# A change to a kernel

A Trainium2 kernel in raw Bass. Each change is traced through the code before it is run; then its result is given, and at the end why.

## The inputs

From the reference program:

~~~python
D_MODEL = 1024
BATCH = 1
SEQ = 512
DEPTH = 1
DEC_BATCH = 8
DEC_SEQ = 1
PAST_LEN = 1024
PAGE_SIZE = 128
LRU_WIDTH = D_MODEL // 2
LRU_BLOCKS = 8
LRU_BLOCK = LRU_WIDTH // LRU_BLOCKS
CONV_WIDTH = 4
LRU_C = 8.0
N_HEADS = 8
N_KV_HEADS = 2
HEAD_DIM = 64
Q_PER_KV = N_HEADS // N_KV_HEADS
ATTN_WIDTH = N_HEADS * HEAD_DIM
KV_WIDTH = N_KV_HEADS * HEAD_DIM
WINDOW = 128
BLOCK = 128
MIX_WIDTH = LRU_WIDTH + ATTN_WIDTH
IN_WIDTH = 2 * LRU_WIDTH + ATTN_WIDTH + 2 * KV_WIDTH
SPLITS = (LRU_WIDTH, 2 * LRU_WIDTH, 2 * LRU_WIDTH + ATTN_WIDTH, 2 * LRU_WIDTH + ATTN_WIDTH + KV_WIDTH)
N_GROUPS = 4
EXPERTS_PER_GROUP = 8
N_EXPERTS = N_GROUPS * EXPERTS_PER_GROUP
TOP_K = 2
D_EXPERT = D_MODEL // 4
DEEPNORM_ALPHA = (2.0 * DEPTH) ** 0.25
DEEPNORM_BETA = (8.0 * DEPTH) ** -0.25
LN_EPS = 1e-5
RMS_EPS = 1e-6
kernel_name = 'hymba_rglru_swa_sink_hier_moe_deepnorm_step'
~~~

The reference program's inputs, by name, type and shape:

~~~text
x_prompt: float32 [1, 512, 1024]
x_sample: float32 [8, 1, 1024]
c_prompt: float32 [1, 1024]
c_sample: float32 [8, 1024]
state_conv: float32 [1, 8, 3, 512]
state_h: float32 [1, 8, 512]
cache_k: float32 [1, 8, 128, 2, 64]
cache_v: float32 [1, 8, 128, 2, 64]
w_ada: float32 [1, 1024, 6144]
b_ada: float32 [1, 6144]
w_in: float32 [1, 1024, 1792]
conv_w: float32 [1, 4, 512]
conv_b: float32 [1, 512]
w_rg_a: float32 [1, 8, 64, 64]
b_rg_a: float32 [1, 8, 64]
w_rg_x: float32 [1, 8, 64, 64]
b_rg_x: float32 [1, 8, 64]
lru_lambda: float32 [1, 512]
sinks: float32 [1, 8]
g_lru: float32 [1, 512]
g_attn: float32 [1, 512]
w_out: float32 [1, 1024, 1024]
ln1_g: float32 [1, 1024]
ln1_b: float32 [1, 1024]
w_group: float32 [1, 1024, 4]
b_group: float32 [1, 4]
w_router: float32 [1, 4, 1024, 8]
b_router: float32 [1, 4, 8]
w_gate: float32 [1, 32, 1024, 256]
w_up: float32 [1, 32, 1024, 256]
w_down: float32 [1, 32, 256, 1024]
ln2_g: float32 [1, 1024]
ln2_b: float32 [1, 1024]
~~~

## The kernel

This version passes the check below. Parts that the changes do not touch are left out, as marked.

~~~python
import concourse.bass as bass
from concourse import mybir
from contextlib import ExitStack
F32 = mybir.dt.float32
BF16 = mybir.dt.bfloat16
I32 = mybir.dt.int32
U32 = mybir.dt.uint32
ALU = mybir.AluOpType
ACT = mybir.ActivationFunctionType
AX = mybir.AxisListType
P = 128
D = 1024
KD = D // P
T = 512
NS = 8
NT = T + NS
TT = T // P
HALF = 256
NC = NS + 1
W = 512
FW = W // P
INW = 1792
CW = 4
LB = 64
NH, NKV, HD = 8, 2, 64
G = NH // NKV
WIN = 128
NG, EPG, NE = 4, 8, 32
DE = 256
CAP = 64
NPAIR = NE // 2
MAXSTEP = (2 * NT + (CAP - 1) * NPAIR) // CAP
RING = 4
AHEAD = RING - 1
TURNS = (MAXSTEP + RING - 1) // RING
MINTURNS = NPAIR // RING
NSTEP = RING * TURNS + RING
ALPHA = 2.0 ** 0.25
LN_EPS = 1e-5
RMS_EPS = 1e-6
SCALE = HD ** -0.5
NEG = -1e30
NOWHERE = 1 << 20
CONV = T + CW - 1 + NS * CW
XC = CONV - (CW - 1)
S0 = T + CW - 1
XH = XC // 2
def build(nc, A, O):
    ctx = ExitStack()
    with ctx:
# ... lines 51 to 57 left out
        def place(name, shape, off, dt=F32):
            return nc.alloc_sbuf_tensor_at(name, shape, dt, offset=off)
        def row(name, shape, region, off, dt=F32):
            return place(name, shape, at[region] + off, dt)
        def small(name, shape, dt=F32):
            n = 1
            for s in shape[1:]:
                n *= s
            n *= 2 if dt == BF16 else 4
            t = place(name, shape, small_at[0], dt)
            small_at[0] += (n + 31) // 32 * 32
            assert small_at[0] <= nc.sbuf_usable_end, small_at
            return t
        late_at = [27648]
        def late(name, shape, dt=F32):
            n = 4
            for d in shape[1:]:
                n *= d
            t = row(name, shape, "w", late_at[0], dt)
            late_at[0] += (n + 31) // 32 * 32
            assert late_at[0] <= size["w"]
            return t
        x_tok = row("x_tok", [P, TT + 1, D], "x", 0)
        hT = row("hT", [P, KD, NT], "h", 0)
        yT = row("yT", [P, 2 * FW, NT], "y", 0)
        xb = row("xb", [P, 2, CONV], "w", 0)
        xc = row("xc", [P, 3, XC], "w", 4384)
# ... lines 85 to 93 left out
        X = row("X", [P, RING, D], "w", 0)
        XT = row("XT", [P, 2, KD, P], "w", 16384)
# ... lines 96 to 102 left out
        ps = row("ps", [P, 2, WIN + 1], "m", 12320)
        psT = row("psT", [P, 2, P], "m", 13376)
        qz = row("qz", [P, NS, 32], "m", 14400)
        pnd = row("pnd", [NS, 2, P], "m", 15424)
        pnm = row("pnm", [P, 2, NS], "m", 16448)
        knv = row("knv", [NS, 2, P], "m", 16512)
        klast = row("klast", [P, P], "m", 17536)
        tails = row("tails", [20, FW, P], "m", 18048)
        mod = row("mod", [P, 5, D], "m", 0)
        sq = row("sq", [P, 2 * FW, NT], "h", 0)
        smod = row("smod", [NS, 4, D], "h", 0)
        ada = row("ada", [P, 4, 2048], "r", 0)
        first = [ada[:, j, :] for j in range(4)] + [row(f"ada_w{j}", [P, 2048], "w", 8192 * j)[:, :] for j in range(2)] + [
            row(f"ada_m{j}", [P, 2048], "m", 8192 * j)[:, :] for j in range(2)]
        win = row("win", [P, 3, KD, 256], "r", 32768)
        crow = row("crow", [NC, D], "r", 57344)
        csil = row("csil", [NC, D], "r", 61440)
        fill = row("fill", [P, 2 * NSTEP], "r", 65536, I32)
        prm = row("prm", [40, P], "r", 66784)
# ... lines 122 to 126 left out
        mT = row("mT", [P, 2, KD, NC], "r", 97472)
        qT = row("qT", [P, FW, NT], "r", 71744)
        kTz = row("kTz", [P, NKV, 2, T], "r", 57344)
        vtok = row("vtok", [P, TT, P], "r", 65536)
        kvT = row("kvT", [P, 2, NT], "r", 67584)
        PT = row("PT", [P, 2, NKV, G * P], "r", 80064)
# ... lines 133 to 138 left out
        LGT = row("LGT", [NG + NE, NT], "r", 90112)
        rs = row("rs", [P, 264], "r", 96448)
        gb = row("gb", [P, D], "r", 67584)
        EXW = 2 * KD * DE + 2 * D
        GU = 2 * KD * DE
        SETS = 3
# ... lines 145 to 147 left out
        yout = row("yout", [P, 2, D], "w", 0)
        ident = small("ident", [P, P])
        mask = small("mask", [P, 2, P])
        tri = small("tri", [P, P], BF16)
        ones_bf = small("ones_bf", [P, P], BF16)
        ones = small("ones", [P, 32])
        iota_e = small("iota_e", [P, NE])
        iota_i = small("iota_i", [P, NE], I32)
        pair_id = small("pair_id", [P, TT + 1, 2, 2], I32)
        bsel = small("bsel", [P, 2, NS])
        par = small("par", [P, 40])
        stT = small("stT", [P, FW, 32])
        sp4 = small("sp4", [P, 2, FW])
        spt = small("spt", [P, 6, FW])
        tail_in = small("tail_in", [P, FW, 20])
        sinks8 = small("sinks8", [P, 2, NH])
        sink_s = small("sink_s", [P, 2])
        mx = small("mx", [P, 2, NH])
        nb = small("nb", [P, 2, NH])
        es = small("es", [P, 2, NH])
        sums = small("sums", [P, 2, NH])
# ... lines 169 to 191 left out
        LG = row("LG", [P, TT + 1, NG + NE], "y", 11776)
# ... lines 193 to 208 left out
        B = [ctx.enter_context(nc.psum_tensor(f"B{i}", [P, 512], F32)) for i in range(8)]
        m_dram = nc.dram_tensor("m_dram", (NC, 6, D), F32).ap()
        h_dram = nc.dram_tensor("h_dram", (NT, D), F32).ap()
        x1_dram = nc.dram_tensor("x1_dram", (NT, D), F32).ap()
        y_dram = nc.dram_tensor("y_dram", (2 * NT, D), F32).ap()
        table = nc.dram_tensor("table", (2 * NSTEP * CAP, 2), I32).ap()
        def sem(name):
            return ctx.enter_context(nc.semaphore(name))
# ... lines 217 to 237 left out
        snb_ready, sexp_done, sP_ready, sPT_ps, sPT_ready, sO_ps, sO_stored = (sem(n) for n in (
            "snb_ready", "sexp_done", "sP_ready", "sPT_ps", "sPT_ready", "sO_ps", "sO_stored"))
        S_ps, S_masked, nb_ready, exp_done, rden_ready, P_ready, Pv_ready = (sem(n) for n in (
            "S_ps", "S_masked", "nb_ready", "exp_done", "rden_ready", "P_ready", "Pv_ready"))
        PT_ps, PT_ready, O_ps, O_stored = (sem(n) for n in ("PT_ps", "PT_ready", "O_ps", "O_stored"))
        sq_ready, ss_sum_ps, ms_ready, rs_ready, rT_ready = (sem(n) for n in (
            "sq_ready", "ss_sum_ps", "ms_ready", "rs_ready", "rT_ready"))
        yg_ready, L_ps, A_ps, L_ready, A_used = (sem(n) for n in (
            "yg_ready", "L_ps", "A_ps", "L_ready", "A_used"))
# ... lines 247 to 264 left out
        ORDER = [0, 8, 1, 9, 2, 10, 3, 11, 12, 13, 4, 5, 6, 7]
        WCH = [0, 4, 1, 5, 6, 2, 3]
        GELU_AT, K_AT = 10, 8
        LAST = [max(q for q in range(len(ORDER)) if ORDER[q] // 2 == c) for c in WCH]
        HALVES = [(0, HALF), (HALF, NT - HALF)]
        TILES = [(t, P) for t in range(TT)] + [(TT, NS)]
        MIX = [(i, t, P if t < TT else NS) for i, t in enumerate([*range(TT - 1), TT, TT - 1])]
        block = ctx.enter_context(nc.Block())
        def pair_rows(ap):
            return ap.rearrange("(p k) n -> p k n", k=KD)
# ... lines 275 to 278 left out
        def _(sp):
# ... lines 280 to 301 left out
            def load_expert(e, p, q, parts=(True, True)):
                got = w_in[p % SETS]
                to = wex[p % SETS]
                if isinstance(e, int):
                    g, u_, d = (w[e].rearrange("p k f -> p (k f)") for w in (wg_d, wu_d, wd_d))
                else:
                    g, u_, d = (w[bass.ds(e, 1)].rearrange("a p k f -> p (a k f)") for w in (wg_d, wu_d, wd_d))
                if parts[0]:
                    sp.dma_start(to[:, q, 0:KD * DE], g).then_inc(got, 16)
                    sp.dma_start(to[:, q, KD * DE:GU], u_).then_inc(got, 16)
                if parts[1]:
                    sp.dma_start(to[:, q, GU:EXW], d).then_inc(down_in[p % SETS], 16)
            md = m_dram.rearrange("i a n -> i (a n)")
            def store_modulation(r, rows_):
                sp.wait_ge(m_ready, 2 * r)
                for g in range(4):
                    c0 = r * 2048 + g * 512
                    sp.dma_start(md[:, c0:c0 + 512], rows_[32 * g:32 * g + NC, :]).then_inc(m_stored, 16)
# ... lines 320 to 326 left out
            store_modulation(2, m_sb2)
            sp.wait_ge(sO_stored, 2)
            sp.wait_ge(state_done, 16 * 8)
            sp.wait_ge(cache_done, 16 * 3)
            sp.wait_ge(m_stored, 16 * 8)
            for n, i in enumerate((2, 4, 3)):
                sp.dma_start(mod[:, n, :], m_dram[NS:NC, i, :].broadcast_to((P, D))).then_inc(mod_in, 16)
            sp.dma_start(mod[:, 3, :], A["ln1_g"].broadcast_to((P, D))).then_inc(mod_in, 16)
            sp.dma_start(mod[:, 4, :], A["ln1_b"].broadcast_to((P, D))).then_inc(mod_in, 16)
            sp.wait_ge(ada_used, 24)
            sp.wait_ge(win_ps, 2 * len(ORDER))
            for q in range(2):
                load_expert(q, 0, q)
            sp.wait_ge(ss_sum_ps, 1)
            for n, i in enumerate((2, 4, 3)):
                sp.dma_start(smod[:, n, :], m_dram[0:NS, i, :]).then_inc(smod_in, 16)
            sp.wait_ge(O_stored, 2 * TT)
            sp.dma_start(wr[:, :, 0:NG], pair_rows(A["w_group"][0])).then_inc(wr_in, 16)
            for g in range(NG):
# ... lines 346 to 362 left out
            for n, a in ((3, "ln2_g"), (4, "ln2_b")):
                sp.dma_start(mod[:, n, :], A[a].broadcast_to((P, D))).then_inc(lnp_in, 16)
            sp.wait_ge(steps_ready, 1)
            def load_pair(i, j):
                last_step = sp.value_load(pend_i[0:1, bass.ds(SETS * i + (j - SETS), 1)], min_val=1, max_val=MAXSTEP)
                for half, done in enumerate((gu_ps, y_ps)):
                    sp.wait_ge(done, last_step)
                    for q in range(2):
                        load_expert(2 * SETS * i + (2 * j + q), j, q, (half == 0, half == 1))
# ... lines 372 to 377 left out
            sp.wait_ge(y_ps, last_step)
            sp.dma_start(mod[:, 0, :], m_dram[NS:NC, 5, :].broadcast_to((P, D))).then_inc(lnp_in, 16)
            sp.dma_start(smod[:, 3, :], m_dram[0:NS, 5, :]).then_inc(lnp_in, 16)
            sp.dma_start(x_tok[:, 0:TT, :], x1_dram[0:T, :].rearrange("(t p) d -> p t d", p=P)).then_inc(lnp_in, 16)
# ... lines 382 to 394 left out
        def _(pool):
            steps = [0]
            def link(ins):
                steps[0] += 1
                ins.then_inc(pool_step, 1)
                pool.wait_ge(pool_step, steps[0])
            def step(ins):
                steps[0] += 1
                ins.then_inc(pool_step, 1)
# ... lines 404 to 433 left out
            for j in range(4):
                pool.dma_start(b_row[32 * j:32 * j + NC, :, :],
                               A["b_ada"].rearrange("a (r j n) -> a r j n", r=3, j=4)[:, 0:2, j, :].broadcast_to((NC, 2, 512))).then_inc(brow_in, 16)
            wa = A["w_ada"][0].rearrange("(p k) n -> p k n", k=KD)
            for j in range(KD, 3 * KD - 4):
# ... lines 439 to 450 left out
            def late_bias_and_states():
                pool.wait_ge(win_ps, 2 * len(ORDER))
                link(pool.memset(b_row2[:, :], 0.0))
                for j in range(4):
                    pool.dma_start(b_row2[32 * j:32 * j + NC, :],
                                   A["b_ada"].rearrange("a (r j n) -> a r j n", r=3, j=4)[:, 2, j, :].broadcast_to((NC, 512))).then_inc(brow_in, 16)
                pool.wait_ge(vt_ready, 4)
                rows_ = tails[:, :, :].rearrange("r f p -> r (f p)")
# ... lines 459 to 499 left out
            def counted(*values):
                values = [v if isinstance(v, int) else pool.to_reg(v) for v in values]
                pool.wait_ge(tab_init, 16)
                return values if len(values) > 1 else values[0]
            def gather(j, s, n):
                pool.tensor_copy(gidx[:, j:j + 1], idx_all[:, bass.ds(s, 1), 0]).then_inc(idx_ready, 1)
                pool.wait_ge(idx_ready, counted(n + 1))
                pool.indirect_dma_start(X[:, j, :], None, h_dram[:, :],
                                        bass.IndirectOffsetOnAxis(ap=gidx[:, j:j + 1], axis=0),
                                        bounds_check=NT - 1, oob_is_err=False).then_inc(X_in[j], 16)
            def scatter(j, s):
                outputs = counted(s + 1)
                pool.wait_ge(y_v, outputs)
                pool.wait_ge(y_a, outputs)
                pool.tensor_copy(sidx[:, j:j + 1], idx_all[:, bass.ds(s, 1), 1]).then_inc(idx_ready, 1)
                pool.wait_ge(idx_ready, counted(AHEAD + 2 * s + 2))
                pool.indirect_dma_start(y_dram[:, :], bass.IndirectOffsetOnAxis(ap=sidx[:, j:j + 1], axis=0),
                                        yo[:, j, :], None, bounds_check=2 * NT - 1,
                                        oob_is_err=False).then_inc(y_out[j], 16)
            def turn(i, peeled):
                for j in range(RING):
                    s = RING * i + j
                    if not (peeled and j == 0):
                        pool.wait_ge(XT_ps, counted(2 * s))
                    gather((j + AHEAD) % RING, s + AHEAD, AHEAD + 2 * s)
                    scatter(j, s)
# ... lines 526 to 549 left out
        def _(act):
            steps = [0]
            def link(ins):
                steps[0] += 1
                ins.then_inc(act_step, 1)
                act.wait_ge(act_step, steps[0])
# ... lines 556 to 563 left out
            act.dma_start(stt_in[24:32, :], A["state_h"][0]).then_inc(small_in, 16)
            act.dma_start(sinks8[:, 0, :], A["sinks"].broadcast_to((P, NH))).then_inc(small_in, 16)
            act.wait_ge(consts, 1)
            for j in range(4):
# ... lines 568 to 593 left out
            def copy_cached_keys():
                for n in range(2):
                    act.wait_ge(kcT_ps, n + 1)
                    act.activation(kbT[:, 4 * n:4 * n + 4, 0:WIN], B[6 + n][:, :].rearrange("p (b w) -> p b w", w=WIN),
                                   ACT.Copy).then_inc(kcT_ready, 1)
            def sample_exponentials():
                act.wait_ge(snb_ready, 1)
                for n in range(2):
                    act.activation(sv[:, 3, n:n + 1], sink_s[:, 0:1], ACT.Exp, bias=sv[:, 2, n:n + 1]).then_inc(sexp_done, 1)
                for n in range(2):
                    act.activation(ps[:, n, :], ps[:, n, :], ACT.Exp, scale=SCALE, bias=sv[:, 2, n:n + 1],
                                   accum_out=sv[:, 4, n:n + 1]).then_inc(sexp_done, 1)
            for q, f in enumerate(ORDER):
                b0 = (q % 2) * 2
                if q < K_AT and q % 2 == 0:
                    act.wait_ge(win_ps, 2 * q + 1)
                    if f >= 2:
                        act.wait_ge(xc_ready, f - 1)
                    act.activation(xb[:, f % 2, CW - 1:CW - 1 + HALF], B[b0][:, 0:HALF], ACT.Copy).then_inc(zin_ready, 1)
                    act.wait_ge(win_ps, 2 * q + 2)
                    act.activation(xb[:, f % 2, CW - 1 + HALF:CW - 1 + T], B[b0 + 1][:, 0:T - HALF], ACT.Copy).then_inc(zin_ready, 1)
                    act.activation(xb[:, f % 2, S0 + CW - 1:CONV:CW], B[b0 + 1][:, T - HALF:NT - HALF], ACT.Copy).then_inc(zin_ready, 1)
                elif q < K_AT:
                    for h, (c0, cn) in enumerate(HALVES):
                        act.wait_ge(win_ps, 2 * q + h + 1)
                        act.activation(qT[:, f - 8, c0:c0 + cn], B[b0 + h][:, 0:cn], ACT.Copy).then_inc(q_ready, 1)
                elif q < GELU_AT:
                    if q == K_AT:
                        act.wait_ge(kz_zero, 2)
                        act.wait_ge(tab_init, 16)
                    for h, (c0, cn) in enumerate(HALVES):
                        act.wait_ge(win_ps, 2 * q + h + 1)
                        if q == K_AT:
                            cp = min(cn, T - c0)
                            for kv in range(NKV):
                                for half in range(2):
                                    act.activation(kTz[64 * half:64 * half + 64, kv, half, c0:c0 + cp],
                                                   B[b0 + h][64 * kv:64 * kv + 64, 0:cp], ACT.Copy)
                        act.activation(kvT[:, q - K_AT, c0:c0 + cn], B[b0 + h][:, 0:cn], ACT.Copy).then_inc(kv_ready, 1)
                else:
# ... lines 634 to 645 left out
            for f in range(FW):
                act.activation(sq[:, f, :], yT[:, f, :], ACT.Square).then_inc(sq_ready, 1)
            def exps(b):
                keys = slice(0, 2 * P) if b else slice(P, 2 * P)
                act.wait_ge(nb_ready, 2 * (b + 1))
                act.activation(es[:, b % 2, :], es[:, b % 2, :], ACT.Exp).then_inc(exp_done, 1)
                for h in range(NH):
                    act.activation(Pm[b % 3][:, h, keys], Pm[b % 3][:, h, keys], ACT.Exp, scale=SCALE,
                                   bias=nb[:, b % 2, h:h + 1], accum_out=sums[:, b % 2, h:h + 1]).then_inc(exp_done, 1)
            def pt_count(b):
                return 0 if b == 0 else 2 + 4 * (b - 1)
            def evacuate_PT(b):
                first = pt_count(b)
                kbs = (0, 1) if b else (1,)
                for n, (kb, kv) in enumerate((kb, kv) for kv in range(NKV) for kb in kbs):
                    act.wait_ge(PT_ps, first + n + 1)
                    if b and n == 0:
                        act.wait_ge(O_ps, b)
                    act.activation(PT[:, kb, kv, :], B[4 + n % 2][:, :], ACT.Copy).then_inc(PT_ready, 1)
            for b in range(TT + 1):
                if b < TT:
                    exps(b)
                if b >= 1:
                    evacuate_PT(b - 1)
            act.wait_ge(sO_stored, 2)
            act.wait_ge(O_stored, 2 * TT)
            for f in range(FW, 2 * FW):
                act.activation(sq[:, f, :], yT[:, f, :], ACT.Square).then_inc(sq_ready, 1)
            act.wait_ge(ms_ready, 1)
            act.activation(rs[:, :], rs[:, :], ACT.Sqrt).then_inc(rs_ready, 1)
            def mixer_out(i, t, n):
                act.wait_ge(L_ps, i + 1)
                if i >= 2:
                    act.wait_ge(h2_ready, i - 1)
                for c in range(2):
                    src = B[c][:, :] if t < TT else B[7][32 * c:32 * c + n, :]
                    act.activation(u[0:n, i % 2, c * 512:(c + 1) * 512], src, ACT.Copy, scale=rT[0:n, t, 0:1]).then_inc(L_ready, 1)
            def xhat(i, t, n):
                act.wait_ge(var_ready, i + 1)
                act.activation(st1[0:n, 1:2], st1[0:n, 0:1], ACT.Sqrt).then_inc(std_ready, 1)
                act.wait_ge(norm_ready, i + 1)
                act.activation(x_tok[0:n, t, :], u[0:n, i % 2, :], ACT.Identity, scale=st1[0:n, 2:3],
                               bias=st1[0:n, 3:4]).then_inc(xhat_ready, 1)
            def copy_h2T(i, t, n):
                act.wait_ge(h2T_ps, 2 * i + 2)
                act.activation(h2T[:, 4:8, t * P:t * P + n], B[5][:, :].rearrange("p (k m) -> p k m", m=P)[:, :, 0:n], ACT.Copy).then_inc(h2T_a, 1)
# ... lines 692 to 703 left out
            def copy_XT(s, n):
                act.wait_ge(XT_ps, 2 * n + 2)
                act.activation(XT[:, s % 2, 4:8, :], B[1][:, :].rearrange("p (k m) -> p k m", m=P), ACT.Copy).then_inc(XT_a, 1)
            def turn(i, peeled):
                for j in range(RING):
                    n = RING * i + j
                    act.wait_ge(gu_ps, n + 1)
                    act.activation(silu_g[:, :], B[2 + j % 2][:, 0:DE], ACT.Silu).then_inc(silu_done, 1)
                    act.wait_ge(zT_ps, n + 1)
                    act.activation(zT[:, :, :], B[4][:, 0:2 * P].rearrange("p (k m) -> p k m", m=P), ACT.Copy).then_inc(zT_ready, 1)
                    copy_XT(j + 1, n + 1)
                    act.wait_ge(y_ps, n + 1)
                    if not peeled:
                        act.wait_ge(y_out[j], 16 * i)
                    act.activation(yo[:, j, 512:D], B[6][:, :], ACT.Copy).then_inc(y_a, 1)
# ... lines 719 to 726 left out
            def xhat2(t, n):
                act.wait_ge(var_ready, TT + 2 + t)
                act.activation(st1[0:n, 1:2], st1[0:n, 0:1], ACT.Sqrt).then_inc(std_ready, 1)
                act.wait_ge(norm_ready, TT + 2 + t)
                act.activation(yy[0:n, t, 0, :], yy[0:n, t, 0, :], ACT.Identity, scale=st1[0:n, 2:3],
                               bias=st1[0:n, 3:4]).then_inc(xhat_ready, 1)
# ... lines 733 to 735 left out
        def _(dve):
            steps = [0]
            def link(ins):
                steps[0] += 1
                ins.then_inc(dve_step, 1)
                dve.wait_ge(dve_step, steps[0])
            def step(ins):
                steps[0] += 1
                ins.then_inc(dve_step, 1)
            def settle():
                dve.wait_ge(dve_step, steps[0])
            dve.wait_ge(cT_ps, 1)
# ... lines 748 to 754 left out
            dve.wait_ge(small_ps, 1)
            dve.tensor_copy(par[:, :], B[5][:, 0:40]).then_inc(small_ready, 1)
            dve.tensor_copy(stT[:, :, :], B[5][:, 64:64 + FW * 32].rearrange("p (f c) -> p f c", c=32)).then_inc(small_ready, 1)
            dve.wait_ge(small_ready, 2)
# ... lines 759 to 780 left out
            def modulation(r):
                dve.wait_ge(ada_used, KD * (r + 1))
                if r != 1:
                    dve.wait_ge(brow_in, 16 * (4 if r == 0 else 8))
                bank, bias, to = (B[7], b_row2, m_sb2) if r == 2 else (B[4], b_row[:, r, :], m_sb[:, r, :])
                link(dve.tensor_tensor(to[:, :], bank[:, :], bias[:, :], ALU.add))
                plus = {0: (64, 128), 1: (0, 64), 2: (0, 128)}[r]
                for p0 in range(plus[0], plus[1], 64):
                    dve.tensor_scalar(to[p0:p0 + 64, :], to[p0:p0 + 64, :], 1.0, None, ALU.add).then_inc(m_ready, 1)
# ... lines 790 to 826 left out
            def lru(f):
# ... lines 828 to 838 left out
                link(dve.tensor_tensor(yT[:, f, T:NT], yT[:, f, T:NT], ti[:, S0:XC:CW], ALU.add))
                dve.tensor_copy(tail_in[:, f, 11:20], yT[:, f, T - 1:NT]).then_inc(lru_done, 1)
            conv(0)
            for f in range(1, FW):
# ... lines 843 to 846 left out
            def times_gate(f):
                dve.wait_ge(gelu_ready, 2 * (f + 1))
                dve.tensor_tensor(yT[:, f, :], yT[:, f, :], gel[:, f, :], ALU.mult).then_inc(ylru, 1)
            dve.wait_ge(vt_ps, 1)
            dve.tensor_copy(vtok[:, :, :], B[5][:, :].rearrange("p (t d) -> p t d", d=P)).then_inc(vt_ready, 1)
# ... lines 852 to 856 left out
            dve.wait_ge(q_ready, 2 * FW)
            for kv in range(NKV):
                for half in range(2):
                    dve.tensor_copy(qz[64 * kv:64 * kv + 64, :, kv * G + half:(kv + 1) * G:2].rearrange("p b i -> p i b"),
                                    qT[64 * half:64 * half + 64, 2 * kv:2 * kv + 2, T:NT]).then_inc(qz_ready, 1)
            dve.wait_ge(kv_ready, 2)
            dve.tensor_copy(kbT[:, :, WIN:WIN + 1], kvT[:, 0, T:NT].rearrange("p (b a) -> p b a", a=1)).then_inc(qz_ready, 1)
# ... lines 864 to 895 left out
            def denominators(b):
                dve.wait_ge(exp_done, (NH + 1) * (b + 1))
                if b >= 2:
                    dve.wait_ge(P_ready, G * (b - 1))
                link(dve.tensor_tensor(sums[:, b % 2, :], sums[:, b % 2, :], es[:, b % 2, :], ALU.add))
                dve.reciprocal(rden[:, b % 2, :], sums[:, b % 2, :]).then_inc(rden_ready, 1)
                dve.wait_ge(rden_ready, b + 1)
                keys = slice(0, 2 * P) if b else slice(P, 2 * P)
                for h in range(G):
                    dve.tensor_scalar(Pm[b % 3][:, h, keys], Pm[b % 3][:, h, keys], rden[:, b % 2, h:h + 1], None,
                                      ALU.mult).then_inc(Pv_ready, 1)
            def store_O(b):
                dve.wait_ge(O_ps, b + 1)
                for kv in range(NKV):
                    for half in range(2):
                        i = dve.tensor_copy(yT[64 * half:64 * half + 64, FW + 2 * kv:FW + 2 * kv + 2, b * P:(b + 1) * P],
                                            B[6][64 * kv:64 * kv + 64, :].rearrange("p (g q) -> p g q", q=P)[:, half::2, :])
                        if half:
                            i.then_inc(O_stored, 1)
                        else:
                            step(i)
            for b in range(TT + 2):
                if b < TT:
                    mask_rows(b)
                if b == 0:
                    dve.wait_ge(sPT_ps, 1)
                    dve.tensor_copy(psT[:, :, :], B[6][:, 0:2 * P].rearrange("p (n m) -> p n m", m=P)).then_inc(sPT_ready, 1)
                    dve.tensor_copy(pnd[:, :, :], B[7][0:NS, 0:2 * P].rearrange("p (n m) -> p n m", m=P)).then_inc(sPT_ready, 1)
                if 1 <= b <= TT:
                    denominators(b - 1)
                if b == 1:
                    dve.wait_ge(sO_ps, 1)
                    for kv in range(NKV):
                        for half in range(2):
                            i = dve.tensor_copy(yT[64 * half:64 * half + 64, FW + 2 * kv:FW + 2 * kv + 2, T:NT].rearrange("p i b -> p b i"),
                                                B[5][64 * kv:64 * kv + 64, 0:NS * 32].rearrange("p (b h) -> p b h", h=32)[:, :, kv * G + half:(kv + 1) * G:2])
                            if half:
                                i.then_inc(sO_stored, 1)
                            else:
                                step(i)
                if b == 2:
                    dve.wait_ge(sq_ready, FW)
                    for f in range(FW):
                        dve.tensor_scalar(yT[:, f, :], yT[:, f, :], par[:, 32 + f:33 + f], None, ALU.mult).then_inc(yg_ready, 1)
                if b >= 2:
                    store_O(b - 2)
                if b == 3:
                    modulation(2)
            dve.wait_ge(ss_sum_ps, 1)
            dve.tensor_scalar(rs[:, :], B[4][:, 0:264], 1.0 / W, RMS_EPS, ALU.mult, ALU.add).then_inc(ms_ready, 1)
            for f in range(FW, 2 * FW):
                dve.tensor_scalar(yT[:, f, :], yT[:, f, :], par[:, 32 + f:33 + f], None, ALU.mult).then_inc(yg_ready, 1)
            dve.wait_ge(rs_ready, 1)
            dve.reciprocal(rs[:, :], rs[:, :]).then_inc(rs_ready, 1)
            dve.wait_ge(ss_sum_ps, 2)
            for c in range(2):
                dve.tensor_copy(rT[:, 0:TT, :].rearrange("p (h c) g -> p h c g", c=2)[:, :, c, :],
                                B[5][:, c * P:(c + 1) * P].rearrange("p (g h x) -> p h g x", g=2, h=2)[:, :, :, 0]).then_inc(rT_ready, 1)
            dve.tensor_copy(rT[0:NS, TT, :], B[5][0:NS, 2 * P:3 * P].rearrange("p (g h x) -> p g h x", g=2, h=2)[:, :, 1, 0]).then_inc(rT_ready, 1)
            dve.wait_ge(rT_ready, 3)
            dve.wait_ge(mod_in, 16 * 5)
            def layer_norm_stats(src, n, i):
                for c in range(2):
                    step(dve.bn_stats(bn[0:n, c, :], src[:, c * 512:(c + 1) * 512]))
                settle()
                link(dve.bn_aggr(mv[0:n, :], bn[0:n, :, :].rearrange("p a b -> p (a b)")))
                dve.tensor_scalar(st1[0:n, 0:1], mv[0:n, 1:2], LN_EPS, None, ALU.add).then_inc(var_ready, 1)
                dve.wait_ge(std_ready, i + 1)
                link(dve.reciprocal(st1[0:n, 2:3], st1[0:n, 1:2]))
                dve.scalar_tensor_tensor(out=st1[0:n, 3:4], in0=mv[0:n, 0:1], scalar=-1.0, in1=st1[0:n, 2:3],
                                         op0=ALU.mult, op1=ALU.mult).then_inc(norm_ready, 1)
            def copy_h2T(i, t, n):
                dve.wait_ge(h2T_ps, 2 * i + 1)
                dve.tensor_copy(h2T[:, 0:4, t * P:t * P + n], B[4][:, :].rearrange("p (k m) -> p k m", m=P)[:, :, 0:n]).then_inc(h2T_v, 1)
# ... lines 970 to 984 left out
            def modulate2(i, t, n):
                scale = mod[:, 1, :] if t < TT else smod[0:NS, 1, :]
                shift = mod[:, 2, :] if t < TT else smod[0:NS, 2, :]
                if i >= 2:
                    dve.wait_ge(h2_stored[i % 2], 16 * (i // 2))
                    dve.wait_ge(h2T_ps, 2 * (i - 1))
                link(dve.scalar_tensor_tensor(out=h2[0:n, i % 2, :], in0=u[0:n, i % 2, :], scalar=mv[0:n, 0:1], in1=scale,
                                              op0=ALU.subtract, op1=ALU.mult))
                dve.scalar_tensor_tensor(out=h2[0:n, i % 2, :], in0=h2[0:n, i % 2, :], scalar=st1[0:n, 2:3], in1=shift,
                                         op0=ALU.mult, op1=ALU.add).then_inc(h2_ready, 1)
            def first_output(i, t, n):
                dve.wait_ge(xhat_ready, i + 1)
                link(dve.tensor_tensor(x_tok[0:n, t, :], x_tok[0:n, t, :], mod[0:n, 3, :], ALU.mult))
                dve.tensor_tensor(x_tok[0:n, t, :], x_tok[0:n, t, :], mod[0:n, 4, :], ALU.add).then_inc(x1_ready, 1)
# ... lines 999 to 1016 left out
            def per_tile(v, n):
                return v.rearrange("p (t a) -> p t a", a=1).broadcast_to((P, TT + 1, n))
            def numbers(n):
                return iota_e[:, 0:n].rearrange("p (a n) -> p a n", a=1).broadcast_to((P, TT + 1, n))
            def first_of(value, best, n, out):
                e_, c_ = eq[:, :, 0:n], cand[:, :, 0:n]
                link(dve.tensor_tensor(e_, value, per_tile(best, n), ALU.is_equal))
                link(dve.scalar_tensor_tensor(out=c_, in0=e_, scalar=-1024.0, in1=numbers(n), op0=ALU.mult, op1=ALU.add))
                link(dve.tensor_reduce(col[:, 6, :], c_, AX.X, ALU.min))
                link(dve.tensor_tensor(out, c_, per_tile(col[:, 6, :], n), ALU.is_equal))
# ... lines 1027 to 1089 left out
            def copy_XT(s, n):
                dve.wait_ge(XT_ps, 2 * n + 1)
                dve.tensor_copy(XT[:, s % 2, 0:4, :], B[0][:, :].rearrange("p (k m) -> p k m", m=P)).then_inc(XT_v, 1)
            def turn(i, peeled):
                for j in range(RING):
                    n = RING * i + j
                    dve.wait_ge(silu_done, n + 1)
                    if not (peeled and j == 0):
                        dve.wait_ge(zT_ps, n)
                    dve.tensor_tensor(z[:, :], silu_g[:, :], B[2 + j % 2][:, DE:2 * DE], ALU.mult).then_inc(z_ready, 1)
                    copy_XT(j + 1, n + 1)
                    dve.wait_ge(y_ps, n + 1)
                    if not peeled:
                        dve.wait_ge(y_out[j], 16 * i)
                    dve.tensor_copy(yo[:, j, 0:512], B[5][:, :]).then_inc(y_v, 1)
# ... lines 1105 to 1112 left out
            for t, n in TILES:
                for c in range(2):
                    dve.tensor_scalar(wdiag[0:n, t, c, 0:n], ident[0:n, 0:n], wt[0:n, t, c:c + 1], None, ALU.mult).then_inc(wdiag_ready, 1)
            dve.wait_ge(lnp_in, 96)
            for t, n in TILES:
# ... lines 1118 to 1131 left out
        def _(pe):
# ... lines 1133 to 1137 left out
            def modulation(chunks):
                for j in chunks:
                    r, k = j // KD, j % KD
                    if r == 1 and k == 0:
                        pe.wait_ge(m_ready, r)
                    if j >= 3 * KD - 4:
                        pe.wait_ge(ada_in[j % 4], 32)
                    elif r:
                        pe.wait_ge(ada2_in[j % 4], 16 * ((j - KD) // 4 + 1))
                    else:
                        pe.wait_ge(ada_in[j] if j < 4 else yy_in[j - 4], 16)
                    w = ada[:, j % 4, :] if r else first[j]
                    for g in range(4):
                        last = pe.matmul(B[7 if r == 2 else 4][32 * g:32 * g + 32, :], cT[:, k, :], w[:, g * 512:(g + 1) * 512],
                                         start=(k == 0), stop=(k == KD - 1))
                    last.then_inc(ada_used, 1)
# ... lines 1154 to 1182 left out
            def evacuated(q):
                if q < K_AT and q % 2 == 0:
                    pe.wait_ge(zin_ready, 3 * (q // 2 + 1))
                elif q < K_AT:
                    pe.wait_ge(q_ready, 2 * (q // 2 + 1))
                elif q < GELU_AT:
                    pe.wait_ge(kv_ready, 2 * (q - K_AT + 1))
                else:
                    pe.wait_ge(gelu_ready, 2 * (q - GELU_AT + 1))
# ... lines 1192 to 1209 left out
            def lru_gate(f, g):
                pe.wait_ge(xc_ready, f + 1)
                if f == 0:
                    pe.wait_ge(wrg_in, 16 * 4)
                    pe.wait_ge(mT_ready, 4)
                for h in range(2):
                    if 2 * f + g:
                        pe.wait_ge(gate_tanh, 4 * f + 2 * (g - 1) + h + 1)
                    pe.matmul(B[6 + h][:, 0:XH], wrg[:, g, f, :], xc[:, f % 3, h * XH:(h + 1) * XH],
                              start=True, stop=True).then_inc(gate_ps, 1)
# ... lines 1220 to 1232 left out
            def cached_keys():
                pe.wait_ge(vt_ready, 4)
                pe.wait_ge(kv_in, 16 * 4)
                for b in range(NS):
                    last = pe.transpose(B[6 + b // 4][:, (b % 4) * P:(b % 4 + 1) * P], kc[:, b, :], ident[:, :])
                    if b % 4 == 3:
                        last.then_inc(kcT_ps, 1)
            def sample_scores():
                pe.wait_ge(kcT_ready, 2)
                pe.wait_ge(qz_ready, 5)
                for b in range(NS):
                    j = b % 4
                    c0 = (b // 4) * (WIN + 1)
                    last = pe.matmul(B[5][32 * j:32 * j + 32, c0:c0 + WIN + 1], qz[:, b, :], kbT[:, b, :], start=True, stop=True)
                last.then_inc(ss_ps, 1)
# ... lines 1248 to 1259 left out
            def scores(b):
                k0 = max(0, b - 1) * P
                kn = (b + 1) * P - k0
                for p in range(NH // 2):
                    if b:
                        pe.wait_ge(S_masked, NH * (b - 1) + 2 * p + 2)
                    pe.matmul(B[p][:, 0:2 * kn], qT[:, p, b * P:(b + 1) * P], kTz[:, p // 2, :, k0:k0 + kn],
                              start=True, stop=True).then_inc(S_ps, 1)
            def pt_count(b):
                return 0 if b == 0 else 2 + 4 * (b - 1)
            def weigh(b):
                first = pt_count(b)
                kbs = (0, 1) if b else (1,)
                n = 0
                for kv in range(NKV):
                    pe.wait_ge(P_ready if kv else Pv_ready, G * (b + 1))
                    for kb in kbs:
                        if first + n >= 2:
                            pe.wait_ge(PT_ready, first + n - 1)
                        for g in range(G):
                            last = pe.transpose(B[4 + n % 2][:, g * P:(g + 1) * P],
                                                Pm[b % 3][:, kv * G + g, kb * P:(kb + 1) * P], ident[:, :])
                        last.then_inc(PT_ps, 1)
                        n += 1
                if b:
                    pe.wait_ge(O_stored, 2 * b)
                pe.wait_ge(PT_ready, first + n)
                for kb in kbs:
                    for kv in range(NKV):
                        last = pe.matmul(B[6][64 * kv:64 * kv + 64, :], vtok[:, b - 1 + kb, 64 * kv:64 * kv + 64],
                                         PT[:, kb, kv, :], start=(kb == kbs[0]), stop=(kb == 1))
                last.then_inc(O_ps, 1)
            evacuated(GELU_AT + 2)
            evacuated(GELU_AT + 3)
            scores(0)
            pe.wait_ge(sP_ready, 2)
            for n in range(2):
                pe.transpose(B[6][:, n * P:(n + 1) * P], ps[:, n, 0:WIN], ident[:, :])
            for n in range(2):
                last = pe.transpose(B[7][0:NS, n * P:(n + 1) * P], pnm[:, n, :], ident[:, :])
            last.then_inc(sPT_ps, 1)
            scores(1)
            pe.wait_ge(sPT_ready, 2)
            for b in range(NS):
                pe.matmul(B[5][:, 32 * b:32 * b + 32], knv[:, 1, :], pnd[:, b // 4, 32 * (b % 4):32 * (b % 4) + 32], start=True, stop=False)
                last = pe.matmul(B[5][:, 32 * b:32 * b + 32], vc[:, b, :], psT[:, b // 4, 32 * (b % 4):32 * (b % 4) + 32],
                                 start=False, stop=True)
            last.then_inc(sO_ps, 1)
            pe.wait_ge(m_ready, 2)
            pe.wait_ge(sO_stored, 2)
            for b in range(TT):
                if b < 3:
                    modulation(range(2 * KD + (0, 4, 6)[b], 2 * KD + (4, 6, 8)[b]))
                if b + 2 < TT:
                    scores(b + 2)
                weigh(b)
            def first_lru_part(c):
                for f in range(FW):
                    last = pe.matmul(B[c][:, :], yT[:, f, 0:P], wout[:, f, c * 512:(c + 1) * 512], start=(f == 0), stop=(f == FW - 1))
                if c:
                    last.then_inc(L_ps, 1)
            pe.wait_ge(S_masked, NH * TT)
            pe.wait_ge(yg_ready, FW)
            pe.wait_ge(wout_in, 16)
            first_lru_part(0)
            pe.wait_ge(PT_ready, pt_count(TT))
            for f in range(FW):
                for g in range(2):
                    pe.wait_ge(sq_ready, 4 * g + f + 1 if g == 0 else 2 * FW)
                    for h in range(2):
                        j = 2 * g + h
                        last = pe.matmul(B[4][32 * j:32 * j + 32, 0:264], ones[:, :], sq[:, 4 * g + f, h * HALF:h * HALF + 264],
                                         start=(f == 0), stop=(f == FW - 1))
            last.then_inc(ss_sum_ps, 1)
            first_lru_part(1)
            pe.wait_ge(rs_ready, 2)
            for c in range(2):
                pe.transpose(B[5][:, c * P:(c + 1) * P], rs[:, c * P:(c + 1) * P], ident[:, :])
            pe.transpose(B[5][0:NS, 2 * P:3 * P], rs[:, 2 * P:2 * P + NS], ident[:, :]).then_inc(ss_sum_ps, 1)
            def project_out(i, t, n, groups=(0, 1)):
                if t == 0:
                    pe.wait_ge(yg_ready, 2 * FW)
                if t < TT:
                    for g in groups:
                        if i:
                            pe.wait_ge(A_used if g else L_ready, 2 * (i if i < TT else i - 1))
                        for f in range(FW):
                            for c in range(2):
                                last = pe.matmul(B[2 * g + c][:, :], yT[:, FW * g + f, t * P:(t + 1) * P],
                                                 wout[:, FW * g + f, c * 512:(c + 1) * 512], start=(f == 0), stop=(f == FW - 1))
                        last.then_inc(A_ps if g else L_ps, 1)
                else:
                    pe.wait_ge(m_ready, 4)
                    for f in range(FW):
                        for g in range(2):
                            for c in range(2):
                                j = 2 * g + c
                                last = pe.matmul(B[7][32 * j:32 * j + n, :], yT[:, FW * g + f, T:NT],
                                                 wout[:, FW * g + f, c * 512:(c + 1) * 512], start=(f == 0), stop=(f == FW - 1))
                    last.then_inc(L_ps, 1)
            def transpose_h2(i, t, n):
                pe.wait_ge(h2_ready, i + 1)
                if i == 0:
                    pe.wait_ge(rT_ready, 3)
                else:
                    pe.wait_ge(h2T_v, i)
                    pe.wait_ge(h2T_a, i)
                for k in range(KD):
                    last = pe.transpose(B[4 + k // 4][:, (k % 4) * P:(k % 4) * P + n], h2[0:n, i % 2, k::KD], ident[0:n, 0:n])
                    if k % 4 == 3:
                        last.then_inc(h2T_ps, 1)
            def logits(bank, c0, cn):
                for k in range(KD):
                    last = pe.matmul(B[bank][0:NG + NE, 0:cn], wr[:, k, :], h2T[:, k, c0:c0 + cn], start=(k == 0), stop=(k == KD - 1))
                last.then_inc(lgT_ps, 1)
            project_out(*MIX[0], groups=(1,))
            for i in range(1, TT):
                project_out(*MIX[i])
                if i < TT - 1:
                    transpose_h2(*MIX[i - 1])
            project_out(*MIX[TT], groups=(0,))
            transpose_h2(*MIX[TT - 2])
            project_out(*MIX[TT], groups=(1,))
            transpose_h2(*MIX[TT - 1])
            pe.wait_ge(wr_in, 16 * 5)
# ... lines 1385 to 1390 left out
            for t, n in TILES:
                last = pe.transpose(B[6][0:n, t * (NG + NE):(t + 1) * (NG + NE)], LGT[:, t * P:t * P + n], ident[0:NG + NE, 0:NG + NE])
            last.then_inc(lg_ps, 1)
            pe.wait_ge(hot_ready, 1)
# ... lines 1395 to 1401 left out
            last.then_inc(rank_ps, 1)
            def transpose_X(j, i, half):
                for k in range(4 * half, 4 * half + 4):
                    last = pe.transpose(B[half][:, (k % 4) * P:(k % 4 + 1) * P], X[:, j, k::KD], ident[:, :])
                last.then_inc(XT_ps, 1)
            def turn(i, peeled):
                for j in range(RING):
# ... lines 1409 to 1412 left out
                    for pl in range(SETS):
                        with pe.If(place == pl):
# ... lines 1415 to 1426 left out
                            for k in range(2):
                                last = pe.transpose(B[4][:, k * P:(k + 1) * P], z[:, k::2], ident[:, :])
                            last.then_inc(zT_ps, 1)
                            transpose_X((j + 1) % RING, i, 1)
# ... lines 1431 to 1463 left out
_INS = ["x_prompt", "x_sample", "c_prompt", "c_sample", "state_conv", "state_h", "cache_k", "cache_v", "w_ada", "b_ada",
# ... lines 1465 to 1467 left out
_OUTS = [(1, T, D), (NS, 1, D), (1, 1, CW - 1, W), (1, 1, W), (1, 1, WIN, NKV, HD), (1, 1, WIN, NKV, HD),
         (1, NS, CW - 1, W), (1, NS, W), (1, NS, WIN, NKV, HD), (1, NS, WIN, NKV, HD)]
def kernel(**inputs):
# ... lines 1471 to 1475 left out
    for name in _INS:
        a = np.ascontiguousarray(inputs[name])
        arrays[f"in_{name}"] = a
        A[name] = nc.dram_tensor(f"in_{name}", a.shape, mybir.dt.from_np(a.dtype), kind="ExternalInput").ap()
    for i, shape in enumerate(_OUTS):
        O.append(nc.dram_tensor(f"out_{i}", shape, F32, kind="ExternalOutput").ap())
# ... lines 1482 to 1485 left out
~~~

## The check

Each version is built for the chip and then run in the instruction-level simulator with its race detector on. The run must end, and the outputs must be finite and agree with the reference within bounds. A version can fail by a data race, a semaphore race, a deadlock, NaN or inf, wrong values, a read of memory that it has not written, or a refusal by the build. The simulator fills memory that was never written with NaN and refuses most reads of bytes that still belong to an earlier tile.

## Change 1, to the kernel above

~~~diff
--- before.py
+++ after.py
@@ -109,7 +109,7 @@
         klast = row("klast", [P, P], "m", 17536)
         tails = row("tails", [20, FW, P], "m", 18048)
         mod = row("mod", [P, 5, D], "m", 0)
-        sq = row("sq", [P, 2 * FW, NT], "h", 0)
+        sq = row("sq", [P, FW, NT], "h", 0)
         smod = row("smod", [NS, 4, D], "h", 0)
         ada = row("ada", [P, 4, 2048], "r", 0)
         first = [ada[:, j, :] for j in range(4)] + [row(f"ada_w{j}", [P, 2048], "w", 8192 * j)[:, :] for j in range(2)] + [
@@ -156,6 +156,7 @@
         pair_id = small("pair_id", [P, TT + 1, 2, 2], I32)
         bsel = small("bsel", [P, 2, NS])
         par = small("par", [P, 40])
+        gA = small("gA", [P, G])
         stT = small("stT", [P, FW, 32])
         sp4 = small("sp4", [P, 2, FW])
         spt = small("spt", [P, 6, FW])
@@ -662,15 +663,17 @@
                     if b and n == 0:
                         act.wait_ge(O_ps, b)
                     act.activation(PT[:, kb, kv, :], B[4 + n % 2][:, :], ACT.Copy).then_inc(PT_ready, 1)
+            def squares(b):
+                act.wait_ge(O_stored, 2 * (b + 1))
+                act.activation(qT[:, :, b * P:(b + 1) * P], B[6][:, :].rearrange("p (g q) -> p g q", q=P), ACT.Square).then_inc(sq_ready, 1)
             for b in range(TT + 1):
                 if b < TT:
                     exps(b)
+                if b >= 2:
+                    squares(b - 2)
                 if b >= 1:
                     evacuate_PT(b - 1)
-            act.wait_ge(sO_stored, 2)
-            act.wait_ge(O_stored, 2 * TT)
-            for f in range(FW, 2 * FW):
-                act.activation(sq[:, f, :], yT[:, f, :], ACT.Square).then_inc(sq_ready, 1)
+            squares(TT - 1)
             act.wait_ge(ms_ready, 1)
             act.activation(rs[:, :], rs[:, :], ACT.Sqrt).then_inc(rs_ready, 1)
             def mixer_out(i, t, n):
@@ -908,8 +911,9 @@
                 dve.wait_ge(O_ps, b + 1)
                 for kv in range(NKV):
                     for half in range(2):
-                        i = dve.tensor_copy(yT[64 * half:64 * half + 64, FW + 2 * kv:FW + 2 * kv + 2, b * P:(b + 1) * P],
-                                            B[6][64 * kv:64 * kv + 64, :].rearrange("p (g q) -> p g q", q=P)[:, half::2, :])
+                        i = dve.tensor_tensor(yT[64 * half:64 * half + 64, FW + 2 * kv:FW + 2 * kv + 2, b * P:(b + 1) * P],
+                                              B[6][64 * kv:64 * kv + 64, :].rearrange("p (g q) -> p g q", q=P)[:, half::2, :],
+                                              gA[64 * kv:64 * kv + 64, half::2].rearrange("p (g q) -> p g q", q=1).broadcast_to((HD, 2, P)), ALU.mult)
                         if half:
                             i.then_inc(O_stored, 1)
                         else:
@@ -924,15 +928,26 @@
                 if 1 <= b <= TT:
                     denominators(b - 1)
                 if b == 1:
+                    for kv in range(NKV):
+                        for half in range(2):
+                            step(dve.tensor_copy(gA[HD * kv:HD * kv + HD, half::2],
+                                                 par[HD * half:HD * half + HD, 32 + FW + 2 * kv:32 + FW + 2 * kv + 2]))
+                    settle()
                     dve.wait_ge(sO_ps, 1)
                     for kv in range(NKV):
                         for half in range(2):
-                            i = dve.tensor_copy(yT[64 * half:64 * half + 64, FW + 2 * kv:FW + 2 * kv + 2, T:NT].rearrange("p i b -> p b i"),
-                                                B[5][64 * kv:64 * kv + 64, 0:NS * 32].rearrange("p (b h) -> p b h", h=32)[:, :, kv * G + half:(kv + 1) * G:2])
+                            heads = B[5][64 * kv:64 * kv + 64, 0:NS * 32].rearrange("p (b h) -> p b h", h=32)[:, :, kv * G + half:(kv + 1) * G:2]
+                            i = dve.tensor_tensor(yT[64 * half:64 * half + 64, FW + 2 * kv:FW + 2 * kv + 2, T:NT].rearrange("p i b -> p b i"), heads,
+                                                  gA[64 * kv:64 * kv + 64, half::2].rearrange("p (b g) -> p b g", b=1).broadcast_to((HD, NS, 2)), ALU.mult)
                             if half:
                                 i.then_inc(sO_stored, 1)
                             else:
                                 step(i)
+                    for kv in range(NKV):
+                        heads = B[5][64 * kv:64 * kv + 64, 0:NS * 32].rearrange("p (b h) -> p b h", h=32)[:, :, kv * G:(kv + 1) * G]
+                        dve.tensor_copy(qT[64 * kv:64 * kv + 64, :, T:NT].rearrange("p g b -> p b g"), heads).then_inc(sO_stored, 1)
+                    dve.wait_ge(sO_stored, 4)
+                    link(dve.tensor_tensor(qT[:, :, T:NT], qT[:, :, T:NT], qT[:, :, T:NT], ALU.mult))
                 if b == 2:
                     dve.wait_ge(sq_ready, FW)
                     for f in range(FW):
@@ -943,8 +958,6 @@
                     modulation(2)
             dve.wait_ge(ss_sum_ps, 1)
             dve.tensor_scalar(rs[:, :], B[4][:, 0:264], 1.0 / W, RMS_EPS, ALU.mult, ALU.add).then_inc(ms_ready, 1)
-            for f in range(FW, 2 * FW):
-                dve.tensor_scalar(yT[:, f, :], yT[:, f, :], par[:, 32 + f:33 + f], None, ALU.mult).then_inc(yg_ready, 1)
             dve.wait_ge(rs_ready, 1)
             dve.reciprocal(rs[:, :], rs[:, :]).then_inc(rs_ready, 1)
             dve.wait_ge(ss_sum_ps, 2)
@@ -1283,6 +1296,7 @@
                         n += 1
                 if b:
                     pe.wait_ge(O_stored, 2 * b)
+                    pe.wait_ge(sq_ready, FW + b)
                 pe.wait_ge(PT_ready, first + n)
                 for kb in kbs:
                     for kv in range(NKV):
@@ -1306,7 +1320,7 @@
                                  start=False, stop=True)
             last.then_inc(sO_ps, 1)
             pe.wait_ge(m_ready, 2)
-            pe.wait_ge(sO_stored, 2)
+            pe.wait_ge(sO_stored, 4)
             for b in range(TT):
                 if b < 3:
                     modulation(range(2 * KD + (0, 4, 6)[b], 2 * KD + (4, 6, 8)[b]))
@@ -1325,20 +1339,18 @@
             pe.wait_ge(PT_ready, pt_count(TT))
             for f in range(FW):
                 for g in range(2):
-                    pe.wait_ge(sq_ready, 4 * g + f + 1 if g == 0 else 2 * FW)
+                    pe.wait_ge(sq_ready, f + 1 if g == 0 else FW + TT)
+                    if g:
+                        pe.wait_ge(O_stored, 2 * TT)
                     for h in range(2):
                         j = 2 * g + h
-                        last = pe.matmul(B[4][32 * j:32 * j + 32, 0:264], ones[:, :], sq[:, 4 * g + f, h * HALF:h * HALF + 264],
+                        last = pe.matmul(B[4][32 * j:32 * j + 32, 0:264], ones[:, :], (sq, qT)[g][:, f, h * HALF:h * HALF + 264],
                                          start=(f == 0), stop=(f == FW - 1))
             last.then_inc(ss_sum_ps, 1)
             first_lru_part(1)
-            pe.wait_ge(rs_ready, 2)
-            for c in range(2):
-                pe.transpose(B[5][:, c * P:(c + 1) * P], rs[:, c * P:(c + 1) * P], ident[:, :])
-            pe.transpose(B[5][0:NS, 2 * P:3 * P], rs[:, 2 * P:2 * P + NS], ident[:, :]).then_inc(ss_sum_ps, 1)
             def project_out(i, t, n, groups=(0, 1)):
                 if t == 0:
-                    pe.wait_ge(yg_ready, 2 * FW)
+                    pe.wait_ge(O_stored, 2 * TT)
                 if t < TT:
                     for g in groups:
                         if i:
@@ -1372,6 +1384,10 @@
                 for k in range(KD):
                     last = pe.matmul(B[bank][0:NG + NE, 0:cn], wr[:, k, :], h2T[:, k, c0:c0 + cn], start=(k == 0), stop=(k == KD - 1))
                 last.then_inc(lgT_ps, 1)
+            pe.wait_ge(rs_ready, 2)
+            for c in range(2):
+                pe.transpose(B[5][:, c * P:(c + 1) * P], rs[:, c * P:(c + 1) * P], ident[:, :])
+            pe.transpose(B[5][0:NS, 2 * P:3 * P], rs[:, 2 * P:2 * P + NS], ident[:, :]).then_inc(ss_sum_ps, 1)
             project_out(*MIX[0], groups=(1,))
             for i in range(1, TT):
                 project_out(*MIX[i])
~~~

### Trace

1. The hunks in order.
- `sq` shrinks from 2*FW to FW slabs (8320 bytes, region "h").
- New `gA` [P, 4] in the small area.
- ACT: new `squares(b)` reads B[6], writes `qT[:, :, b*P:(b+1)*P]` and increments `sq_ready`. The old squares of `yT` and their `sO_stored` and `O_stored` waits go.
- DVE: `store_O` multiplies by `gA`.
- DVE at b == 1: fills `gA`, multiplies the sample heads by it, copies raw heads to `qT[..., T:NT]` (`sO_stored` reaches 4), squares them.
- DVE: four late gain multiplies and their `yg_ready` increments go.
- PE: `weigh` gains `sq_ready >= FW + b`; `sO_stored` wait becomes 4; the sums read `(sq, qT)[g]`; `project_out` waits on `O_stored`; the `rs` transposes move in the text.

2. Is the smaller `sq` still covering its reads? ACT writes slabs f = 0..3 and PE reads `sq` only for g = 0, f = 0..3. The widest slice is 256..520 of 520. `smod` lands in "h" only after `ss_sum_ps` 1, which follows all those reads. `gA` takes 32 padded bytes.

3. Is `gA` the right gain? `gA[64*kv+d, half+2i] = par[64*half+d, 36+2*kv+i]`. The old code scaled slab FW+2kv+i at partition 64*half+d by `par` column 32+FW+2kv+i, the same number. The last column is 36+2+1 = 39 of 40. `par` was written by DVE, with a `small_ready` wait, long before. The four copies use `step`, then `settle()` waits for all four, so the multiplies read complete bytes.

4. Are the new DVE multiplies legal? One input is PSUM (B[6] or B[5]) and one is SBUF `gA`, both from partition 64*kv. The Trainium skill's PSUM page limits a VectorE instruction to one tensor input from PSUM, and this keeps it; there are not two SBUF inputs to differ in quadrant. `store_O` shapes are [64,2,128] against [64,2,1] broadcast. Sample shapes are [64,8,2] against [64,1,2] broadcast. The output starting at 64*half is the shift the old copy made.

5. Does the ACT square collide with `store_O` on B[6]? Same-bank accesses of two engines collide even when both read, per the PSUM page. For b = 0, `squares(0)` waits `O_stored >= 2`. Each `store_O` increments at kv 0 half 1 and kv 1 half 1, and the second is the last instruction, so both DVE reads of B[6] have gone before, DVE being a strict FIFO queue with its pipeline drained between instructions. For b = 3 the wait is 8, all increments. The next DVE read of B[6] waits `O_ps` 2, which needs PE's `weigh(1)` matmuls, which wait `sq_ready >= 5`. The four LRU squares plus `squares(0)` make exactly 5. For b = 3 the wait is 7: `squares(2)`. After the last block PE waits FW + TT = 8 before the g = 1 sums, ahead of any later use of B[6] printed.

6. Can the new waits close a cycle? ACT order is exps0; exps1, evac0; exps2, squares0, evac1; exps3, squares1, evac2; squares2, evac3; squares3.
- First trip: `squares(0)` needs `store_O(0)` at DVE b = 2, after `denominators(1)`, which needs exps1, already issued. `store_O(0)` needs `weigh(0)`, which needs evac0, also earlier.
- Middle: `weigh(1)` transposes may begin, with `PT_ready` waits served by evac1 after squares0; its matmul needs `sq_ready` 5, already produced. `squares(1)` needs `store_O(1)` at DVE b = 3, behind `denominators(2)`, which needs exps2, done. `weigh(1)` needs evac1, earlier than squares1.
- DVE's `modulation(2)` at b = 3 needs PE's chunks before `weigh(2)`; those follow `weigh(1)`, and no ACT step after squares1 is needed for them.
- Last: `squares(2)` needs `denominators(3)` (exps3, done) and evac2 (done). `squares(3)` follows evac3.
The lines inside `mask_rows` are left out; its exps3 dependence reaches scores(3), issued before `weigh(1)`, so ACT's exps3 has nothing behind squares1 to wait for in the printed lines.

7. Does overwriting `qT` destroy queries still needed? `scores(b)` reads only columns b*P to (b+1)*P, and PE issues `scores(b)` before `weigh(b)`. `O_ps` b+1, then `O_stored` 2(b+1), precede the square. `scores(b+2)` reads disjoint columns. PE matmuls complete in order by the TensorE page.

8. And the sample columns T:NT? Readers printed are the four `qz` copies. `sample_scores` waits `qz_ready` 5, and DVE's overwrite follows `sO_ps`, which follows those scores. The copy is [64,8,4] on each side, with head kv*G+g going to slab g. `dve.wait_ge(sO_stored, 4)` closes the same-engine read-after-write that the VectorE page warns of, and `link` waits for the square.

9. Does PE overwrite B[5] while the sample heads are read? `weigh(0)` uses B[4] and B[5] for transposes, after `pe.wait_ge(sO_stored, 4)`. The third and fourth increments are the raw copies, the last B[5] readers; the in-place square touches SBUF only. DVE can reach 4 before `weigh(0)` because it needs only exps(0), scores(0..1) and `sO_ps`. SP's wait of 2 still implies `sO_ps`, so PE is done with the "m" tensors before `mod` overwrites them.

10. Are the g = 1 sums fed by complete data? Columns 0..511 are covered by `sq_ready` 8. Columns 512..519 are squared with `link`, so DVE issues later `store_O` increments only after them, and PE waits `O_stored` 8. The sum over 128 partitions and four slabs covers all eight heads, without gain, as before: a permutation of the old values. `ones` and width 264 fit B[4]; `PT_ready >= pt_count(TT)` = 14 frees B[4].

11. Does something else write `qT`'s bytes in its longer life? `qT` occupies 71744..80064 in "r". `kvT` ends at 71744, `gb` at 71680, `PT` starts at 80064, `LGT` at 90112, `rs` at 96448. The offsets of `wr`, `h2T`, `wout` and `wex` are left out. SP's `wr` load is the one gated by `O_stored` 2*TT alone, so its place matters but is not printed. `h2T` copies follow PE transposes behind the sums.

12. Who relied on the removed waits? ACT's `O_stored` 2*TT recurs in `squares(TT-1)`; `sO_stored` is implied by it on DVE's order. `project_out` with t = 0 needs gained attention slabs: `O_stored` 8 gives blocks 0..3 and `sO_stored` 4 the samples. The LRU slabs keep `yg_ready >= FW`; no printed wait wants more than four now.

13. Did the `rs` transposes move? Only function definitions lie between the old and new place, so PE's instruction order is unchanged.

14. No fault is found in the printed lines. The riskiest new access is ACT's read of B[6], between DVE's reads and PE's next write; `act.wait_ge(O_stored, 2 * (b + 1))` and `pe.wait_ge(sq_ready, FW + b)` close it. What remains is the unseen placement of `wr` and its neighbours. The forecast is a pass.

Verdict before the run: it passes the check (chance of passing: 88 in 100).

### Result

The version passed the check. It also gave the right result on a Trainium2 chip.

## Why change 1 passed

A near version failed with a data race:

~~~text
PsumBankConflict: PSUM bank conflict (core 0): Activation READ(B6) and the earlier DVE READ(B6) both use PSUM bank 6, partitions 0-31, and nothing orders them: the earlier instruction is DVE instruction #232 and engine Activation is only synchronized with DVE instructions through #220.
Prior Instruction I-1970 : DVE TensorTensor out=[dt.float32@yT_51_set+268320:[[4160, 64], [520, 2], [1, 128]]] in=[dt.float32@B6_set+128:[[512, 64], [256, 2], [1, 128]], dt.float32@gA_130_set+1:[[4, 64], [2, 2], [0, 128]]] op=AluOpType.mult  update:S[O_stored]++1
[cut]
~~~

From that version to this one:

~~~diff
--- before.py
+++ after.py
@@ -665,5 +665,5 @@
                     act.activation(PT[:, kb, kv, :], B[4 + n % 2][:, :], ACT.Copy).then_inc(PT_ready, 1)
             def squares(b):
-                act.wait_ge(O_ps, b + 1)
+                act.wait_ge(O_stored, 2 * (b + 1))
                 act.activation(qT[:, :, b * P:(b + 1) * P], B[6][:, :].rearrange("p (g q) -> p g q", q=P), ACT.Square).then_inc(sq_ready, 1)
             for b in range(TT + 1):
~~~

The riskiest spot is B[6]. After `weigh(b)`, both `store_O(b)` on DVE and the new `squares(b)` on ACT read that bank.

The PSUM page of the Trainium skill gives the rule: two engines on one bank and 32-partition quadrant at the same time collide, reads against reads included. While both use that bank and quadrant, only an order between them helps.

Here `act.wait_ge(O_stored, 2 * (b + 1))` supplies it. Each `store_O` raises `O_stored` twice, and the second rise is on its fourth and last multiply, so ACT reads B[6] after DVE has finished. `pe.wait_ge(sq_ready, FW + b)` then keeps the matmuls of `weigh(b)`, for b of 1 or more, off the bank until ACT has read it.

The near version waited `O_ps >= b + 1` instead. That increment also releases `store_O`, so nothing ordered the two readers. Its message names an ACT read of B6 against an earlier DVE multiply reading `B6_set+128` with `gA_130_set+1` and updating `O_stored`: the kv = 0, half = 1 multiply of `store_O`. ACT is "only synchronized with DVE instructions through #220", and this one is #232. By the PSUM page such a collision raises an error and mostly corrupts reads on trn2; the near version on a chip is not run.

The trace in hindsight. Step 5 decided it, by the right cause.

Step 5 is false in "both DVE reads of B[6]": a `store_O` reads B[6] four times.

Step 6 is false in "those follow `weigh(1)`": of the eight chunks of `modulation(2)`, four are issued before `weigh(0)`, two before `weigh(1)` and only the last two after it.

Step 9 is incomplete in "needs only": DVE also waits `sPT_ps` at b == 0, which `sO_ps` implies.

Step 11 is false in "gated by `O_stored` 2*TT alone": `sp.wait_ge(ss_sum_ps, 1)` stands earlier on SP and follows the last `qT` sum. So the `wr` doubt in steps 11 and 14 closes in print.

Step 6 rested partly on the left-out `mask_rows`; the passing run shows that no deadlock arose there.

To carry over. When a change adds a second engine's read of a PSUM bank and 32-partition quadrant, check that something orders the two readers, such as a wait for the first reader's last instruction, rather than only the shared producer's increment, and that the next write is ordered after both.
